# A change to a kernel

A Trainium2 kernel in Tile for eight cores. Each change is traced through the code before it is run; then its result is given, and at the end why.

## The inputs

From the reference program:

~~~python
D_MODEL = 1024
BATCH = 1
SEQ = 1024
DEPTH = 1
CHUNK = 64
HEAD_DIM = 64
EPS = 1e-6
ROPE_THETA = 10000.0
A_HEADS = 4
A_LEFT_CHUNKS = 8
A_BAND = (A_LEFT_CHUNKS + 1) * CHUNK
REL_CLIP = 128
B_HEADS = 4
IDX_HEADS = 4
IDX_DIM = 64
TOPK_MAX = 256
Q_BLOCK = 128
C_WIDTH = 512
C_BLOCKS = 8
C_BLOCK_DIM = C_WIDTH // C_BLOCKS
C_CONV = 4
LRU_C = 8.0
N_BRANCH = 3
A_WIDTH = A_HEADS * HEAD_DIM
B_WIDTH = B_HEADS * HEAD_DIM
MIX_WIDTH = A_WIDTH + B_WIDTH + C_WIDTH
D_FF = -(-8 * D_MODEL // (3 * 256)) * 256
IN_SPLITS = (A_WIDTH, A_WIDTH, A_WIDTH,
             B_WIDTH, B_WIDTH, B_WIDTH,
             IDX_HEADS * IDX_DIM, IDX_DIM, IDX_HEADS,
             C_WIDTH, C_WIDTH,
             N_BRANCH * D_MODEL)
D_IN = sum(IN_SPLITS)
kernel_name = "hybrid_chunk_attn_dsa_rglru_gated"
~~~

## The kernel

This version passes the check below.

~~~python
import numpy as np
from concourse import mybir, bass
import concourse.tile as tile
F32 = mybir.dt.float32
F16 = mybir.dt.float16
BF = mybir.dt.bfloat16
ALU = mybir.AluOpType
ACT = mybir.ActivationFunctionType
AX = mybir.AxisListType
CORES = ("core_a", "core_b", "hbm")
RG = [list(range(8))]
NEG = -1e30
NBIS = 12
def input_shard_spec():
    return {
        "x": (None, CORES, None),
        "conv_w": (None, None, CORES),
        "conv_b": (None, CORES),
        "lru_wa": (None, CORES, None, None),
        "lru_wx": (None, CORES, None, None),
        "lru_ba": (None, CORES),
        "lru_bx": (None, CORES),
        "lru_lambda": (None, CORES),
        "b_gate": (None, CORES),
    }
def _tables():
    pos = np.arange(1024, dtype=np.float32)
    inv = (1.0 / (10000.0 ** (np.arange(0, 64, 2, dtype=np.float32) / 64.0))).astype(np.float32)
    ang = pos[:, None] * inv[None, :]
    cos, sin = np.cos(ang), np.sin(ang)
    rope = np.concatenate([cos, cos, -sin, sin], axis=1).astype(np.float32)
    i = np.arange(1024)
    adm = np.where((i[None, :] // 64) <= (i[:, None] // 64), 0.0, 8.0).astype(np.float32)
    ma = np.zeros((8, 128, 640), np.float32)
    for r in range(8):
        q = 128 * r + 127 - np.arange(128)
        k = 128 * r - 512 + np.arange(640)
        d = q[:, None] // 64 - k[None, :] // 64
        ok = (d >= 0) & (d <= 8) & (k[None, :] >= 0)
        ma[r] = np.where(ok, 0.0, NEG)
    return rope, adm, ma.reshape(1024, 640)
def kernel(tc, ins, outs):
    import ml_dtypes
    from contextlib import ExitStack
    nc = tc.nc
    out = outs[0]
    bf = ml_dtypes.bfloat16
    rope_np, adm_np, ma_np = _tables()
    rope_d = nc.inline_tensor(rope_np, name="rope_tab")
    adm_d = nc.inline_tensor(adm_np.astype(bf), name="adm_tab")
    ma_d = nc.inline_tensor(ma_np.astype(bf), name="ma_tab")
    eye = np.eye(128, dtype=np.float32)
    id16_d = nc.inline_tensor(eye.astype(np.float16), name="id16_tab")
    h16_d = nc.inline_tensor(np.concatenate([2000.0 * eye, -np.triu(np.ones((128, 128), np.float32))], 1).astype(np.float16), name="h16_tab")
    idb_d = nc.inline_tensor(np.concatenate([eye, eye[:, ::-1]], 1).astype(bf), name="idb_tab")
    io8_d = nc.inline_tensor(np.tile(np.arange(1, 9, dtype=np.float32), (128, 1)), name="io8_tab")
    kr_d = nc.inline_tensor((np.arange(1, 1025, dtype=np.float32) - 2000.0)[None, :].astype(np.float16), name="kr_tab")
    V, S, PE, gp, SP = nc.vector, nc.scalar, nc.tensor, nc.gpsimd, nc.sync
    with ExitStack() as es:
        cp = es.enter_context(tc.sbuf_pool(name="const", bufs=1))
        ap_ = es.enter_context(tc.sbuf_pool(name="acts", bufs=1))
        wp = es.enter_context(tc.sbuf_pool(name="wts", bufs=12))
        dp = es.enter_context(tc.tile_pool(name="scr", bufs=1, space=bass.MemoryType.DRAM))
        pmm = es.enter_context(tc.psum_pool(name="pmm", bufs=2))
        ptr = es.enter_context(tc.psum_pool(name="ptr", bufs=2))
        psc = es.enter_context(tc.psum_pool(name="psc", bufs=2))
        def dep(a, b, sync=True):
            tc.add_manual_dep(a.ins, b.ins.name, mybir.DependencyInfo(
                mybir.DependencyClass.Sync if sync else mybir.DependencyClass.NoSync,
                mybir.DependencyReason.DATA), reason="order")
        wq = []
        def wdma(o, i, after=None):
            d = SP.dma_start(out=o, in_=i)
            if after is not None:
                dep(d, after)
            if len(wq) >= 3:
                dep(d, wq[-3])
            wq.append(d)
            return d
        def wcols(view, c0, n, after=None, nm="w"):
            t = wp.tile([128, 8, 512], BF, name=nm, tag="w")
            for k in range(0, 8, 4):
                wdma(t[:, k:k + 4, :n], view[:, k:k + 4, c0:c0 + n], after)
            return t
        fl = lambda a: a.rearrange("p a b -> p (a b)")
        kiA = cp.tile([128, 8, 128], F16, name="kiA", tag="kiA")
        hTas = [wp.tile([128, 8, 4, 128], F16, name="hTa%d" % q, tag="w") for q in range(2)]
        kvBa = wp.tile([128, 8, 512], F16, name="kvBa", tag="w")
        kAa = wp.tile([64, 8, 512], F16, name="kAa", tag="w")
        vAa = wp.tile([128, 8, 256], F16, name="vAa", tag="w")
        ycT = cp.tile([128, 4, 128], F16, name="ycT")
        gts = wp.tile([128, 24, 128], F16, name="gts", tag="w")
        gtv = gts[:].rearrange("p (r j) t -> p r j t", j=3)
        hTav = [t[:].rearrange("p r k t -> p r (k t)") for t in hTas]
        es.enter_context(tc.manual_schedule())
        cc_es = ExitStack()
        cc = cc_es.enter_context(tc.collective(
            replica_groups=RG, sems=8,
            shared_outs=[kiA[:], hTav[0], hTav[1], kvBa[:], kAa[:], vAa[:], ycT[:], gtv]))
        def send(i, dst, src, **kw):
            if not kw:
                kw = dict(repeat="R p f -> S p R f")
            inc = cc.remote_dma_broadcast_einops(dst, src, remote_sem=cc.sems[i], **kw)
            cc.wait_inc(cc.sems[i], inc, acquire=[dst])
        S.preload_act_table_set("natural_log_exp_and_others")
        x = cp.tile([128, 1024], BF, name="x")
        SP.dma_start(out=x[:], in_=ins["x"][0])
        wi = ins["w_in"][0].rearrange("(k p) c -> p k c", p=128)
        id16 = cp.tile([128, 128], F16, name="id16")
        SP.dma_start(out=id16[:], in_=id16_d[:])
        gm = cp.tile([128, 1024], BF, name="gm", tag="gmf")
        SP.dma_start(out=gm[:], in_=ins["g_mix"][0].partition_broadcast(128))
        w_idx = wcols(wi, 1536, 324)
        pid = SP.partition_id()
        ppid = PE.partition_id()
        win = [(ppid + (4 + j)) % 8 for j in range(5)]
        rope = cp.tile([128, 2, 64], F32, name="rope")
        SP.dma_start(out=rope[:], in_=rope_d[bass.ds(pid * 128, 128), :].rearrange("p (a b) -> p a b", a=2))
        gains = cp.tile([128, 5, 64], BF, name="gains")
        SP.dma_start(out=gains[:, 2, :], in_=ins["g_idx_k"][0].partition_broadcast(128))
        rbt = cp.tile([128, 2, 4], BF, name="rbt")
        rel = ins["rel_bias"][0]
        for j in range(2):
            SP.dma_start(out=rbt[:, j, :], in_=rel[:, j * 128:(j + 1) * 128].rearrange("h t -> t h"))
        rb4 = cp.tile([4, 1], BF, name="rb4")
        SP.dma_start(out=rb4[:], in_=rel[:, 256:257])
        idb = cp.tile([128, 2, 128], BF, name="idb")
        SP.dma_start(out=idb[:], in_=idb_d[:].rearrange("p (a b) -> p a b", a=2))
        w_cxy = wp.tile([128, 8, 192], BF, name="w_cxy", tag="w")
        wdma(w_cxy[:, :, 0:64], wi[:, :, bass.ds(pid * 64 + 1860, 64)])
        wdma(w_cxy[:, :, 64:128], wi[:, :, bass.ds(pid * 64 + 2372, 64)])
        w_a0 = wp.tile([128, 8, 512], BF, name="w_a0", tag="w")
        wdma(w_a0[:, 0:4, :], wi[:, 0:4, 0:512])
        prm = cp.tile([8, 128], BF, name="prm")
        eps = cp.tile([128, 1], F32, name="eps")
        gp.memset(eps[:], 1e-6)
        eps2 = cp.tile([128, 1], F32, name="eps2")
        gp.memset(eps2[:], 1e-30)
        pm = cp.tile([128, NBIS, 2], F32, name="pm")
        wid = 0.125
        for n in range(NBIS):
            gp.memset(pm[:, n, 0:1], -wid)
            gp.memset(pm[:, n, 1:2], wid)
            wid /= 2
        Tt = cp.tile([128, NBIS + 1], F32, name="Tt")
        gp.memset(Tt[:, 0:1], 0.0)
        wax = cp.tile([128, 2, 128], BF, name="wax")
        gp.memset(wax[:], 0.0)
        cxh = cp.tile([128, 516], F16, name="cxh")
        gp.memset(cxh[0:64, 0:3], 0.0)
        rev = cp.tile([4, 768], BF, name="rev")
        gp.memset(rev[:], 0.0)
        ones1 = cp.tile([1, 128], F16, name="ones1")
        gp.memset(ones1[:], 1.0)
        h16 = cp.tile([128, 1152], F16, name="h16")
        gp.memset(h16[:, 256:1152], -1.0)
        CB = cp.tile([128, 3, 64], F32, name="CB")
        SB = cp.tile([128, 3, 64], F32, name="SB")
        GA = cp.tile([128, 2, 64], F32, name="GA")
        def rope_gain(j):
            gp.tensor_tensor(out=CB[:, j, :], in0=rope[:, 0, :], in1=gains[:, j, :], op=ALU.mult)
            gp.tensor_tensor(out=SB[:, j, 0:32], in0=rope[:, 1, 0:32], in1=gains[:, j, 32:64], op=ALU.mult)
            gp.tensor_tensor(out=SB[:, j, 32:64], in0=rope[:, 1, 32:64], in1=gains[:, j, 0:32], op=ALU.mult)
            if j == 0:
                gp.tensor_scalar(out=CB[:, 0, :], in0=CB[:, 0, :], scalar1=0.125, scalar2=None, op0=ALU.mult)
                gp.tensor_scalar(out=SB[:, 0, :], in0=SB[:, 0, :], scalar1=0.125, scalar2=None, op0=ALU.mult)
        rope_gain(2)
        gp.tensor_copy(w_cxy[:, :, 128:192], w_cxy[:, :, 0:64])
        def rstd(ss, n, cnt, nm):
            l = cp.tile([128, cnt], F32, name=nm + "_l")
            S.activation(l[:], ss, ACT.Ln, scale=1.0 / n, bias=eps[:])
            r = cp.tile([128, cnt], F32, name=nm + "_r")
            S.activation(r[:], l[:], ACT.Exp, scale=-0.5)
            return r
        def transpose(src, n):
            t = ptr.tile([128, 8, 128], F16, name="tr", tag="tr")
            for j in range(n):
                PE.transpose(t[:, j, :], src(j), id16[:])
            return t
        def norm_T(src, r, g, nm):
            h = ap_.tile([128, 1024], F16, name=nm, tag="h")
            res = []
            for q in range(2):
                c = slice(q * 512, q * 512 + 512)
                V.scalar_tensor_tensor(out=h[:, c], in0=src[:, c], scalar=r[:], in1=g[:, c], op0=ALU.mult, op1=ALU.mult)
                t = transpose(lambda j: h[:, q * 512 + j * 128:q * 512 + (j + 1) * 128], 4)
                hT = cp.tile([128, 4, 128], F16, name=nm + "T%d" % q)
                (S.copy if q == 0 else V.tensor_copy)(hT[:], t[:, 0:4, :])
                res.append(hT)
            return res
        junk = ap_.tile([128, 1024], BF, name="sq", tag="jk")
        ssx = cp.tile([128, 1], F32, name="ssx")
        S.activation(junk[:], x[:], ACT.Square, accum_out=ssx[:])
        rx = rstd(ssx[:], 1024, 1, "x")
        hTq = norm_T(x, rx, gm, "h")
        def proj(w, c0, n):
            p = pmm.tile([128, 512], F32, name="mm", tag="mm")
            for k in range(8):
                PE.matmul(p[:, :n], lhsT=hTq[k // 4][:, k % 4, :], rhs=w[:, k, c0:c0 + n], start=(k == 0), stop=(k == 7))
            return p
        pk = proj(w_idx, 256, 64)
        pz = pmm.tile([128, 512], F32, name="mm", tag="mm")
        for k in range(8):
            PE.matmul(pz[:, 0:256], lhsT=hTq[k // 4][:, k % 4, :], rhs=w_idx[:, k, 0:256], start=(k == 0), stop=(k == 7))
        for k in range(8):
            PE.matmul(pz[:, 256:260], lhsT=hTq[k // 4][:, k % 4, :], rhs=w_idx[:, k, 320:324], start=(k == 0), stop=(k == 7))
        sqi = ap_.tile([128, 64], BF, name="sqi", tag="jk")
        ssk = cp.tile([128, 1], F32, name="ssk")
        kz = cp.tile([128, 64], F32, name="kz")
        V.tensor_copy(kz[:], pk[:, 0:64])
        S.activation(sqi[:], kz[:], ACT.Square, accum_out=ssk[:])
        rk = rstd(ssk[:], 64, 1, "ki")
        kA = cp.tile([128, 64], F32, name="kA")
        kB = cp.tile([128, 64], F32, name="kB")
        V.tensor_tensor(out=kB[:, 0:32], in0=kz[:, 32:64], in1=SB[:, 2, 0:32], op=ALU.mult)
        V.tensor_tensor(out=kB[:, 32:64], in0=kz[:, 0:32], in1=SB[:, 2, 32:64], op=ALU.mult)
        V.tensor_tensor(out=kA[:], in0=kz[:], in1=CB[:, 2, :], op=ALU.mult)
        V.tensor_tensor(out=kA[:], in0=kA[:], in1=kB[:], op=ALU.add)
        ki2 = cp.tile([128, 2, 64], F16, name="ki2")
        bc = lambda a, n: a.unsqueeze(1).broadcast_to([128, n, a.shape[-1]])
        V.tensor_scalar(out=ki2[:], in0=bc(kA[:], 2), scalar1=rk[:], scalar2=None, op0=ALU.mult)
        t = transpose(lambda j: fl(ki2[:]), 1)
        kiT = cp.tile([128, 128], F16, name="kiT")
        ki_done = S.copy(kiT[:], t[:, 0, :])
        send(0, kiA[:], kiT[:])
        send(1, hTav[0], fl(hTq[0][:]))
        send(2, hTav[1], fl(hTq[1][:]))
        zi = cp.tile([128, 260], F32, name="zi")
        V.tensor_copy(zi[:], pz[:, :260])
        zq = zi[:, 0:256].rearrange("p (a b) -> p a b", a=4)
        qA = cp.tile([128, 4, 64], F32, name="qA")
        qB = cp.tile([128, 4, 64], F32, name="qB")
        V.tensor_tensor(out=qA[:], in0=zq, in1=bc(rope[:, 0, :], 4), op=ALU.mult)
        V.tensor_tensor(out=qB[:, :, 0:32], in0=zq[:, :, 32:64], in1=bc(rope[:, 1, 0:32], 4), op=ALU.mult)
        V.tensor_tensor(out=qB[:, :, 32:64], in0=zq[:, :, 0:32], in1=bc(rope[:, 1, 32:64], 4), op=ALU.mult)
        qi = cp.tile([128, 256], F16, name="qi")
        V.tensor_tensor(out=qi[:].rearrange("p (a b) -> p a b", a=4), in0=qA[:], in1=qB[:], op=ALU.add)
        pr = pmm.tile([128, 512], F32, name="prb", tag="mm")
        PE.matmul(pr[:4, 0:128], lhsT=rbt[:, 1, :], rhs=idb[:, 1, :], start=True, stop=True)
        PE.matmul(pr[:4, 128:256], lhsT=rbt[:, 0, :], rhs=idb[:, 1, :], start=True, stop=True)
        rb4f = cp.tile([4, 1], F32, name="rb4f")
        S.copy(rb4f[:], rb4[:])
        S.activation(rev[:, 0:512], rev[:, 0:512], ACT.Identity, bias=rb4f[:])
        S.copy(rev[:, 512:768], pr[:4, 0:256])
        t = transpose(lambda j: qi[:, j * 128:(j + 1) * 128], 2)
        qiT = cp.tile([128, 2, 128], F16, name="qiT")
        V.tensor_copy(qiT[:], t[:, 0:2, :])
        w_ab = wp.tile([128, 8, 512], BF, name="w_ab", tag="w")
        wdma(w_a0[:, 4:8, :], wi[:, 4:8, 0:512], after=ki_done)
        for k in range(0, 8, 4):
            wdma(w_ab[:, k:k + 4, 0:256], wi[:, k:k + 4, 512:768])
        SP.dma_start(out=prm[0:4, 0:64], in_=ins["conv_w"][0])
        for j, nm in enumerate(("conv_b", "lru_ba", "lru_bx", "lru_lambda")):
            SP.dma_start(out=prm[4 + j:5 + j, 0:64], in_=ins[nm][:, :])
        bgr = cp.tile([3, 128], BF, name="bgr")
        SP.dma_start(out=bgr[:], in_=ins["b_gate"][0].rearrange("(c d) -> c d", c=3))
        SP.dma_start(out=gains[:, 3:5, :], in_=ins["qk_gain_a"][0].partition_broadcast(128))
        SP.dma_start(out=gains[:, 0:2, :], in_=ins["qk_gain_b"][0].partition_broadcast(128))
        rev_d = dp.tile([4, 768], BF, name="rev_d")
        rvw = SP.dma_start(out=rev_d[:], in_=rev[:])
        adm = cp.tile([128, 1024], BF, name="adm", tag="adm")
        wdma(adm[:], adm_d[bass.ds(pid * 128, 128), :], after=ki_done)
        mA = ap_.tile([128, 640], BF, name="mA")
        SP.dma_start(out=mA[:], in_=ma_d[bass.ds(pid * 128, 128), :])
        HM = ap_.tile([128, 4, 640], BF, name="HM", tag="HM")
        src = rev_d[:, 0:640]
        src = bass.AP(src.tensor, src.offset, [[1, 128], [768, 4], [1, 640]])
        rd = SP.dma_start(out=HM[:], in_=src)
        dep(rd, rvw)
        for g, nm in enumerate(("lru_wa", "lru_wx")):
            for q in range(2):
                SP.dma_start(out=wax[64 * q:64 * q + 64, g, 64 * q:64 * q + 64], in_=ins[nm][0, 0])
        w_g = wp.tile([128, 8, 384], BF, name="w_g", tag="w")
        for k in range(0, 8, 4):
            wdma(w_g[:, k:k + 4, :], wi[:, k:k + 4, bass.ds(pid * 384 + 2884, 384)])
        w_b0 = wcols(wi, 768, 512)
        for k in range(0, 8, 4):
            wdma(w_ab[:, k:k + 4, 256:512], wi[:, k:k + 4, 1280:1536])
        wdma(h16[:, 0:256], h16_d[:])
        krow = ap_.tile([1, 1024], F16, name="krow", tag="sel")
        SP.dma_start(out=krow[:], in_=kr_d[:])
        io8 = cp.tile([128, 8], F32, name="io8")
        SP.dma_start(out=io8[:], in_=io8_d[:])
        acc = ap_.tile([128, 1024], F32, name="acc", tag="acc")
        def i_scores(hh, outs_):
            b0 = 64 * (hh % 2)
            for c in range(2):
                PE.matmul(outs_[c], lhsT=qiT[b0:b0 + 64, hh // 2, :],
                          rhs=kiA[b0:b0 + 64, c * 4:(c + 1) * 4, :], start=True, stop=True)
        sc0 = psc.tile([128, 1024], F32, name="sc", tag="sc")
        sc1 = psc.tile([128, 1024], F32, name="sc", tag="sc")
        sc2 = [ptr.tile([128, 512], F32, name="sch", tag="tr") for _ in range(2)]
        i_scores(0, [sc0[:, 0:512], sc0[:, 512:1024]])
        i_scores(1, [sc1[:, 0:512], sc1[:, 512:1024]])
        i_scores(2, [t_[:] for t_ in sc2])
        sc3 = psc.tile([128, 1024], F32, name="sc", tag="sc")
        i_scores(3, [sc3[:, 0:512], sc3[:, 512:1024]])
        wsc = lambda hh: zi[:, 256 + hh:257 + hh]
        V.tensor_scalar(out=acc[:], in0=sc0[:], scalar1=0.0, scalar2=wsc(0), op0=ALU.max, op1=ALU.mult)
        for hh, ps in ((1, [sc1[:]]), (2, [t_[:] for t_ in sc2]), (3, [sc3[:]])):
            rl = ap_.tile([128, 1024], F32, name="rl", tag="rl", bufs=2)
            n_ = 1024 // len(ps)
            for q, p_ in enumerate(ps):
                S.activation(rl[:, q * n_:(q + 1) * n_], p_, ACT.Relu)
            V.scalar_tensor_tensor(out=acc[:], in0=rl[:], scalar=wsc(hh), in1=acc[:], op0=ALU.mult, op1=ALU.add)
        gp.tensor_copy(prm[:, 64:128], prm[:, 0:64])
        pq = pmm.tile([128, 512], F32, name="pq", tag="mm")
        PE.matmul(pq[:, 0:8], lhsT=prm[:], rhs=idb[:8, 0, 0:8], start=True, stop=True)
        PE.matmul(pq[:, 8:11], lhsT=bgr[:], rhs=idb[:3, 0, 0:3], start=True, stop=True)
        smp = cp.tile([128, 11], F32, name="smp")
        S.copy(smp[:], pq[:, 0:11])
        smf = cp.tile([128, 16], F32, name="smf")
        S.activation(smf[:, 5:6], smp[:, 7:8], ACT.Abs)
        S.activation(smf[:, 6:7], smf[:, 5:6], ACT.Exp, scale=-1.0)
        S.activation(smf[:, 7:8], smf[:, 6:7], ACT.Ln, bias=1.0)
        gp.tensor_scalar(out=smf[:, 1:3], in0=smp[:, 5:7], scalar1=0.5, scalar2=None, op0=ALU.mult)
        gp.tensor_scalar(out=smf[:, 8:11], in0=smp[:, 8:11], scalar1=0.5, scalar2=None, op0=ALU.mult)
        sp = smf[:, 3:4]
        gp.tensor_scalar(out=smf[:, 4:5], in0=smp[:, 7:8], scalar1=-1.0, scalar2=0.0, op0=ALU.mult, op1=ALU.max)
        gp.tensor_tensor(out=sp, in0=smf[:, 4:5], in1=smf[:, 7:8], op=ALU.add)
        cc2 = cp.tile([128, 2], F32, name="cc2")
        gp.tensor_scalar(out=cc2[:, 0:1], in0=sp, scalar1=4.0, scalar2=None, op0=ALU.mult)
        gp.tensor_scalar(out=cc2[:, 1:2], in0=sp, scalar1=-4.0, scalar2=None, op0=ALU.mult)
        gp.tensor_scalar(out=GA[:, 0, :], in0=gains[:, 3, :], scalar1=0.125, scalar2=None, op0=ALU.mult)
        gp.tensor_copy(GA[:, 1, :], gains[:, 4, :])
        dw = cp.tile([128, 4, 128], F16, name="dw")
        for j in range(4):
            gp.tensor_scalar(out=dw[:, j, :], in0=id16[:], scalar1=smp[:, j:j + 1], scalar2=None, op0=ALU.mult)
        rope_gain(0)
        rope_gain(1)
        def qk_stats(pzz, nm):
            z = ap_.tile([128, 8, 64], F32, name="z" + nm, tag="zqk", bufs=2)
            S.copy(fl(z[:]), pzz[:, :512])
            sq = ap_.tile([128, 8, 64], F32, name="sq" + nm, tag="sqqk", bufs=2)
            S.activation(sq[:], z[:], ACT.Square)
            return z, sq
        v4 = lambda a: a.rearrange("p (g n) d -> p g n d", g=2)
        h4 = lambda a: a.unsqueeze(1).broadcast_to([128, 4, a.shape[-1]])
        pza = proj(w_a0, 0, 512)
        za, sqa = qk_stats(pza, "a")
        pzv = proj(w_ab, 0, 256)
        vA_ = cp.tile([128, 256], F16, name="vA_")
        S.copy(vA_[:], pzv[:, :256])
        nz = ap_.tile([128, 1024], F16, name="nz", tag="P", bufs=2)
        S.activation(nz[:], acc[:], ACT.Sign)
        eq0 = ap_.tile([128, 1024], F16, name="eq0", tag="P", bufs=2)
        S.activation(eq0[:], nz[:], ACT.Square)
        pA = pmm.tile([128, 512], F32, name="pA", tag="mm")
        pB = pmm.tile([128, 512], F32, name="pB", tag="mm")
        def cxy(ks):
            for p_, c0, r0 in ((pA, 0, 0), (pB, 64, 4)):
                for k in ks:
                    PE.matmul(p_[:], lhsT=w_cxy[:, k, c0:c0 + 128], rhs=hTas[k // 4][:, r0:r0 + 4, k % 4, :],
                              start=(k == 0), stop=(k == 7))
        cxy(range(0, 4))
        cxy(range(4, 8))
        tk = cp.tile([128, 16], F32, name="tk")
        V.tensor_reduce(out=tk[:, 0:1], in_=acc[:], axis=AX.X, op=ALU.max, apply_absolute_value=True)
        V.tensor_scalar(out=tk[:, 1:2], in0=tk[:, 0:1], scalar1=1e-30, scalar2=4.0, op0=ALU.max, op1=ALU.mult)
        V.reciprocal(tk[:, 2:3], tk[:, 1:2])
        ssa = cp.tile([128, 8], F32, name="ssa")
        V.tensor_reduce(out=ssa[:], in_=sqa[:], axis=AX.X, op=ALU.add)
        s16 = ap_.tile([128, 1024], F16, name="s16", tag="s16")
        V.scalar_tensor_tensor(out=s16[:], in0=acc[:], scalar=tk[:, 2:3], in1=adm[:], op0=ALU.mult, op1=ALU.subtract)
        s32 = ap_.tile([128, 1024], F32, name="s32")
        ra = rstd(ssa[:], 64, 8, "a")
        S.activation(s32[:], acc[:], ACT.Copy, scale=tk[:, 2:3])
        qka = ap_.tile([128, 8, 64], F16, name="qka", tag="qk16", bufs=2)
        for g in (1, 0):
            c = slice(4 * g, 4 * g + 4)
            gp.tensor_tensor(out=za[:, c, :], in0=za[:, c, :], in1=ra[:, c].unsqueeze(2).broadcast_to([128, 4, 64]), op=ALU.mult)
            gp.tensor_tensor(out=qka[:, c, :], in0=za[:, c, :], in1=h4(GA[:, g, :]), op=ALU.mult)
        C = cp.tile([128, NBIS], F32, name="C")
        LH = cp.tile([128, NBIS, 2], F32, name="LH")
        jk = ap_.tile([128, 1024], BF, name="jk", tag="jk")
        def bisect(n):
            V.tensor_scalar(out=jk[:], in0=s16[:], scalar1=Tt[:, n:n + 1], scalar2=-255.5, op0=ALU.is_ge, op1=ALU.add,
                            accum_out=C[:, n:n + 1])
            V.tensor_tensor(out=LH[:, n, :], in0=pm[:, n, :], in1=Tt[:, n:n + 1].broadcast_to([128, 2]), op=ALU.add)
            V.scalar_tensor_tensor(out=Tt[:, n + 1:n + 2], in0=C[:, n:n + 1], scalar=LH[:, n, 0:1], in1=LH[:, n, 1:2],
                                   op0=ALU.max, op1=ALU.min)
        for n in range(0, 9):
            bisect(n)
        cyt = cp.tile([128, 512], F16, name="cyt")
        S.copy(cxh[0:64, 3:515], pA[0:64, :])
        S.copy(cxh[64:128, 0:3], pA[0:64, 509:512])
        S.copy(cyt[0:64, :], pA[64:128, :])
        qkaf = fl(qka[:])
        t = ptr.tile([128, 8, 128], F16, name="tr", tag="tr")
        for j in range(4):
            PE.transpose(t[0:64, j, :], qkaf[:, 256 + j * 64:256 + (j + 1) * 64], id16[:])
        kaT = cp.tile([64, 4, 128], F16, name="kaT")
        S.copy(kaT[:], t[0:64, 0:4, :])
        S.copy(cxh[64:128, 3:515], pB[64:128, :])
        S.copy(cyt[64:128, :], pB[0:64, :])
        send(4, kAa[:], fl(kaT[:]))
        send(7, vAa[:], vA_[:])
        t = ptr.tile([128, 512], F32, name="trq", tag="tr")
        for j in range(4):
            PE.matmul(t[0:64, j * 128:(j + 1) * 128], lhsT=qkaf[:, j * 64:(j + 1) * 64], rhs=idb[:, 1, :], start=True, stop=True)
        qaT = cp.tile([64, 4, 128], F16, name="qaT")
        S.copy(fl(qaT[:]), t[0:64, :])
        eT = transpose(lambda j: eq0[:, j * 128:(j + 1) * 128], 8)
        eqT = ap_.tile([128, 8, 128], F16, name="eqT", tag="PT", bufs=2)
        S.copy(eqT[:], eT[:])
        gp.tensor_tensor(out=s32[:], in0=s32[:], in1=adm[:], op=ALU.subtract)
        for hh in range(4):
            gp.tensor_tensor(out=HM[:, hh, :], in0=HM[:, hh, :], in1=mA[:], op=ALU.add)
        pu = pmm.tile([128, 512], F32, name="pu", tag="mm")
        for j in range(4):
            PE.matmul(pu[:], lhsT=dw[:, j, :], rhs=cxh[:, j:j + 512], start=(j == 0), stop=(j == 3))
        u = ap_.tile([128, 512], F16, name="u")
        S.activation(u[:], pu[:], ACT.Identity, bias=smp[:, 4:5])
        g1 = ap_.tile([128, 512], F32, name="g1")
        S.activation(g1[:], cyt[:], ACT.Square)
        gp.tensor_scalar(out=g1[:], in0=g1[:], scalar1=0.044715, scalar2=1.0, op0=ALU.mult, op1=ALU.add)
        gp.tensor_tensor(out=g1[:], in0=g1[:], in1=cyt[:], op=ALU.mult)
        pzk = psc.tile([128, 1024], F32, name="pzk", tag="sc")
        for c in range(2):
            cs = slice(c * 512, (c + 1) * 512)
            PE.matmul(pzk[:, cs], lhsT=h16[:, 0:128], rhs=eq0[:, cs], start=True, stop=False)
            PE.matmul(pzk[:, cs], lhsT=ones1[:], rhs=krow[:, cs], start=False, stop=False)
            for i in range(4 * c + 4):
                lo = max(i * 128, c * 512)
                PE.matmul(pzk[:, lo:(c + 1) * 512], lhsT=eqT[:, i, :], rhs=h16[:, 128 + lo - i * 128:128 + (c + 1) * 512 - i * 128],
                          start=False, stop=(i == 4 * c + 3))
        zk = ap_.tile([128, 1024], F16, name="zk")
        S.copy(zk[:], pzk[:])
        gown = wp.tile([128, 3, 1024], F16, name="gown", tag="w")
        def gate(jj, th_):
            p = pmm.tile([128, 512], F32, name="pgt", tag="mm")
            for k in range(8):
                PE.matmul(p[:], lhsT=w_g[:, k, jj * 128:(jj + 1) * 128], rhs=hTas[k // 4][:, 4 * th_:4 * th_ + 4, k % 4, :],
                          start=(k == 0), stop=(k == 7))
            def fin():
                S.activation(gown[:, jj, th_ * 512:(th_ + 1) * 512], p[:], ACT.Tanh, scale=0.5, bias=smf[:, 8 + jj:9 + jj])
            return fin
        def gate_one(jj):
            gp.tensor_scalar(out=gown[:, jj, :], in0=gown[:, jj, :], scalar1=1.0, scalar2=None, op0=ALU.add)
        g_ = gate(0, 0)
        g_()
        pgs = []
        for g in range(2):
            pg = pmm.tile([128, 512], F32, name="pg", tag="mm")
            PE.matmul(pg[:], lhsT=wax[:, g, :], rhs=u[:], start=True, stop=True)
            pgs.append(pg)
        rr = ap_.tile([128, 512], F32, name="rr")
        S.activation(rr[:], pgs[0][:], ACT.Tanh, bias=smf[:, 1:2], scale=0.5)
        ii = ap_.tile([128, 512], F32, name="ii")
        S.activation(ii[:], pgs[1][:], ACT.Tanh, bias=smf[:, 2:3], scale=0.5)
        ty = ap_.tile([128, 512], F32, name="ty")
        S.activation(ty[:], rr[:], ACT.Tanh, bias=cc2[:, 0:1], scale=cc2[:, 0:1])
        aa = rr
        S.activation(aa[:], rr[:], ACT.Exp, bias=cc2[:, 1:2], scale=cc2[:, 1:2])
        t1 = ap_.tile([128, 512], F32, name="t1")
        S.activation(t1[:], aa[:], ACT.Square)
        g_ = gate(0, 1)
        g_()
        pzb = proj(w_b0, 0, 512)
        kvB = cp.tile([128, 512], F16, name="kvB")
        zb, sqb = qk_stats(pzb, "b")
        pzv = proj(w_ab, 256, 256)
        S.copy(kvB[:, 256:512], pzv[:, :256])
        gp.tensor_scalar(out=t1[:], in0=t1[:], scalar1=1.0, scalar2=None, op0=ALU.add)
        gp.tensor_tensor(out=t1[:], in0=t1[:], in1=ty[:], op=ALU.mult)
        gp.tensor_scalar(out=ii[:], in0=ii[:], scalar1=1.0, scalar2=0.5, op0=ALU.add, op1=ALU.mult)
        gp.tensor_tensor(out=ii[:], in0=ii[:], in1=u[:], op=ALU.mult)
        S.activation(g1[:], g1[:], ACT.Tanh, scale=0.7978845608028654)
        S.preload_act_table_set("natural_log_exp_and_others")
        ssb = cp.tile([128, 8], F32, name="ssb")
        V.tensor_reduce(out=ssb[:], in_=sqb[:], axis=AX.X, op=ALU.add)
        rb = rstd(ssb[:], 64, 8, "b")
        S.activation(t1[:], t1[:], ACT.Ln, bias=eps2[:])
        S.activation(t1[:], t1[:], ACT.Exp, scale=0.5)
        A = ap_.tile([128, 8, 64], F32, name="bA", tag="qkA")
        B = ap_.tile([128, 8, 64], F32, name="bB", tag="qkB")
        qkb = ap_.tile([128, 8, 64], F16, name="qkb", tag="qk16", bufs=2)
        for g in (1, 0):
            c = slice(4 * g, 4 * g + 4)
            gp.tensor_tensor(out=A[:, c, :], in0=zb[:, c, :], in1=h4(CB[:, g, :]), op=ALU.mult)
            gp.tensor_tensor(out=B[:, c, 0:32], in0=zb[:, c, 32:64], in1=h4(SB[:, g, 0:32]), op=ALU.mult)
            gp.tensor_tensor(out=B[:, c, 32:64], in0=zb[:, c, 0:32], in1=h4(SB[:, g, 32:64]), op=ALU.mult)
            gp.tensor_tensor(out=A[:, c, :], in0=A[:, c, :], in1=B[:, c, :], op=ALU.add)
            gp.tensor_tensor(out=qkb[:, c, :], in0=A[:, c, :], in1=rb[:, c].unsqueeze(2).broadcast_to([128, 4, 64]), op=ALU.mult)
        for n in range(9, NBIS):
            bisect(n)
        hi = tk[:, 3:4]
        V.tensor_scalar(out=hi, in0=Tt[:, NBIS:NBIS + 1], scalar1=2 * wid, scalar2=None, op0=ALU.add)
        yrow = cp.tile([128, 2, 256], F16, name="yrow")
        yT = cp.tile([128, 2, 2, 128], F16, name="yT")
        st = cp.tile([128, 2, 4, 4], F32, name="st")
        def a_scores(hh):
            ps = psc.tile([128, 1024], F32, name="sc", tag="sc")
            for s in range(5):
                PE.matmul(ps[:, s * 128:(s + 1) * 128], lhsT=qaT[:, hh, :],
                          rhs=kAa[:, bass.ds(win[s], 1), hh * 128:(hh + 1) * 128], start=True, stop=True)
            return ps
        def b_scores(hh):
            ps = psc.tile([128, 1024], F32, name="sc", tag="sc")
            b0 = 64 * (hh % 2)
            for c in range(2):
                PE.matmul(ps[:, c * 512:(c + 1) * 512], lhsT=qbT[b0:b0 + 64, hh // 2, :],
                          rhs=kvBa[b0:b0 + 64, c * 4:(c + 1) * 4, (hh // 2) * 128:(hh // 2 + 1) * 128],
                          start=True, stop=True)
            return ps
        def sm_max(ps, ncol, br, hh):
            m_ = ap_.tile([128, 1024], F32, name="ms", tag="rl", bufs=2)
            V.tensor_tensor_reduce(out=m_[:, :ncol], in0=ps[:, :ncol], in1=(HM[:, hh, :] if br == 0 else sel[:]),
                                   scale=-1.0, scalar=1e38, op0=ALU.add, op1=ALU.min, accum_out=st[:, br, hh, 0:1])
            return m_
        def sm_exp(m_, ncol, br, hh):
            P = ap_.tile([128, 1024], F16, name="P", tag="P", bufs=2)
            S.activation(P[:, :ncol], m_[:, :ncol], ACT.Exp, bias=st[:, br, hh, 0:1], scale=-1.0, accum_out=st[:, br, hh, 1:2])
            return P
        def sm_T(P, nb):
            return transpose(lambda j: P[:, j * 128:(j + 1) * 128], nb)
        def sm_evac(t, nb, dve):
            PT = ap_.tile([128, 8, 128], F16, name="PT", tag="PT", bufs=2)
            if dve:
                h2 = (nb + 1) // 2
                V.tensor_copy(PT[:, :h2, :], t[:, :h2, :])
                S.copy(PT[:, h2:nb, :], t[:, h2:nb, :])
            else:
                S.copy(PT[:, :nb, :], t[:, :nb, :])
            return PT
        def sm_pv(PT, nb, br, hh, vsl, dve, po=None):
            if po is None:
                po = pmm.tile([128, 512], F32, name="po", tag="mm")
            for j in range(nb):
                PE.matmul(po[:, :64], lhsT=PT[:, j, :], rhs=vsl(j), start=(j == 0), stop=(j == nb - 1))
            V.reciprocal(st[:, br, hh, 2:3], st[:, br, hh, 1:2])
            if dve:
                V.tensor_scalar(out=yrow[:, br, hh * 64:(hh + 1) * 64], in0=po[:, :64], scalar1=st[:, br, hh, 2:3],
                                scalar2=None, op0=ALU.mult)
            else:
                S.activation(yrow[:, br, hh * 64:(hh + 1) * 64], po[:, :64], ACT.Copy, scale=st[:, br, hh, 2:3])
        def y_transpose(br):
            if br == 0:
                t = ptr.tile([128, 4, 128], F32, name="tr0", tag="tr")
                for j in range(2):
                    PE.matmul(t[:, j, :], lhsT=yrow[:, 0, j * 128:(j + 1) * 128], rhs=idb[:, 1, :], start=True, stop=True)
            else:
                t = transpose(lambda j: yrow[:, br, j * 128:(j + 1) * 128], 2)
            V.tensor_copy(yT[:, br], t[:, 0:2, :])
        qkf = fl(qkb[:])
        t = transpose(lambda j: qkf[:, 256 + j * 128:256 + (j + 1) * 128], 2)
        S.copy(kvB[:, 0:256], fl(t[:, 0:2, :]))
        send(3, kvBa[:], kvB[:])
        vA = lambda hh: (lambda j: vAa[:, bass.ds(win[j], 1), hh * 64:(hh + 1) * 64])
        gate_one(0)
        pss = {0: a_scores(0), 1: a_scores(1)}
        ms, Ps = {}, {}
        ub = ap_.tile([128, 1024], F32, name="ub", tag="acc")
        V.scalar_tensor_tensor(out=ub[:], in0=s16[:], scalar=hi, in1=s32[:], op0=ALU.is_ge, op1=ALU.subtract, reverse1=True)
        ms[0] = sm_max(pss[0], 640, 0, 0)
        ms[1] = sm_max(pss[1], 640, 0, 1)
        g_ = gate(1, 0)
        g_()
        Ps[0] = sm_exp(ms[0], 640, 0, 0)
        Ps[1] = sm_exp(ms[1], 640, 0, 1)
        t = transpose(lambda j: qkf[:, j * 128:(j + 1) * 128], 2)
        qbT = cp.tile([128, 2, 128], F16, name="qbT")
        S.copy(qbT[:], t[:, 0:2, :])
        gp.tensor_tensor(out=ii[:], in0=ii[:], in1=t1[:], op=ALU.mult)
        gp.tensor_scalar(out=g1[:], in0=g1[:], scalar1=1.0, scalar2=0.5, op0=ALU.add, op1=ALU.mult)
        gp.tensor_tensor(out=g1[:], in0=g1[:], in1=cyt[:], op=ALU.mult)
        Cn = cp.tile([128, 2, NBIS], F32, name="Cn")
        m8 = cp.tile([128, 8], F32, name="m8")
        j8 = cp.tile([128, 8], F32, name="j8")
        gtm = ap_.tile([128, 1024], BF, name="gtm", tag="s16")
        sel = ap_.tile([128, 1024], BF, name="sel", tag="sel")
        th = tk[:, 8:9]
        e0 = tk[:, 9:10]
        def fin1():
            V.tensor_scalar(out=Cn[:, 0, :], in0=C[:], scalar1=255.5, scalar2=None, op0=ALU.add)
            V.scalar_tensor_tensor(out=Cn[:, 1, :], in0=C[:], scalar=0.0, in1=Cn[:, 0, :], op0=ALU.is_lt, op1=ALU.mult)
            V.max(out=m8[:], in_=ub[:])
            V.tensor_reduce(out=tk[:, 4:5], in_=Cn[:, 1, :], axis=AX.X, op=ALU.max)
            V.tensor_scalar(out=tk[:, 5:6], in0=tk[:, 4:5], scalar1=-1.0, scalar2=256.0, op0=ALU.mult, op1=ALU.add)
            V.tensor_scalar(out=tk[:, 6:7], in0=tk[:, 5:6], scalar1=8.0, scalar2=None, op0=ALU.min)
            V.scalar_tensor_tensor(out=j8[:], in0=io8[:], scalar=tk[:, 6:7], in1=m8[:], op0=ALU.is_equal, op1=ALU.mult,
                                   accum_out=tk[:, 7:8])
        def fin2():
            V.tensor_scalar(out=th, in0=tk[:, 7:8], scalar1=-2.0, scalar2=None, op0=ALU.max)
            V.tensor_scalar(out=e0, in0=th, scalar1=0.0, scalar2=None, op0=ALU.is_equal)
            V.tensor_scalar(out=j8[:], in0=m8[:], scalar1=th, scalar2=None, op0=ALU.is_gt, op1=ALU.add, accum_out=tk[:, 11:12])
            V.scalar_tensor_tensor(out=tk[:, 10:11], in0=e0, scalar=1e-30, in1=th, op0=ALU.mult, op1=ALU.add)
            V.scalar_tensor_tensor(out=tk[:, 12:13], in0=tk[:, 5:6], scalar=tk[:, 11:12], in1=e0, op0=ALU.subtract, op1=ALU.mult)
        def fin3():
            V.tensor_scalar(out=gtm[:], in0=s32[:], scalar1=tk[:, 10:11], scalar2=NEG, op0=ALU.is_lt, op1=ALU.mult)
            V.tensor_scalar(out=tk[:, 13:14], in0=tk[:, 12:13], scalar1=-2000.0, scalar2=None, op0=ALU.add)
            zs = ap_.tile([128, 1024], BF, name="zs", tag="jk")
            V.tensor_scalar(out=zs[:], in0=zk[:], scalar1=tk[:, 13:14], scalar2=NEG, op0=ALU.is_gt, op1=ALU.mult)
            V.tensor_tensor(out=sel[:], in0=gtm[:], in1=zs[:], op=ALU.max)
        pss[2] = a_scores(2)
        pss[3] = a_scores(3)
        fin1()
        g_ = gate(1, 1)
        g_()
        gate_one(1)
        ms[2] = sm_max(pss[2], 640, 0, 2)
        ms[3] = sm_max(pss[3], 640, 0, 3)
        fin2()
        fin3()
        poA = psc.tile([128, 4, 256], F32, name="poA", tag="sc")
        def a_head(hh):
            t = sm_T(Ps[hh], 5)
            PT = sm_evac(t, 5, False)
            if hh + 2 < 4:
                Ps[hh + 2] = sm_exp(ms[hh + 2], 640, 0, hh + 2)
            sm_pv(PT, 5, 0, hh, vA(hh), False, poA[:, hh, :])
        a_head(0)
        g_ = gate(2, 0)
        a_head(1)
        g_()
        g_ = gate(2, 1)
        g_()
        gate_one(2)
        send(6, gtv, gown[:], rearrange="R p j (S t) -> S p R j t", sizes={"S": 8})
        a_head(2)
        a_head(3)
        wbr = ins["w_branch"][0]
        wba = wp.tile([128, 4, 1024], BF, name="wba", tag="w")
        wdma(wba[:], wbr[0:512, :].rearrange("(k p) c -> p k c", p=128))
        wbc = wp.tile([128, 4, 1024], BF, name="wbc", tag="w")
        wdma(wbc[:], wbr[512:1024, :].rearrange("(p j) c -> p j c", j=4))
        wo = ins["w_out"][0].rearrange("(k p) c -> p k c", p=128)
        wos = [wcols(wo, hf * 512, 512) for hf in range(2)]
        gf = cp.tile([128, 1024], BF, name="gf", tag="gmf")
        SP.dma_start(out=gf[:], in_=ins["g_ffn"][0].partition_broadcast(128))
        hs = ap_.tile([128, 512], F32, name="hs")
        ini = cp.tile([128, 1], F32, name="ini")
        yc = ap_.tile([64, 1024], F16, name="yc")
        mg = ap_.tile([128, 8, 128], F32, name="mg", tag="acc")
        mgT = cp.tile([128, 8, 128], F16, name="mgT", tag="kiA")
        srcs = {0: (wba, 0, 2, lambda k: yT[:, 0, k, :]), 2: (wbc, 0, 4, lambda k: ycT[:, k, :]), 1: (wba, 2, 2, lambda k: yT[:, 1, k, :])}
        def br_mm(b, hf):
            w, k0, nk, rh = srcs[b]
            p = pmm.tile([128, 4, 128], F32, name="mmT", tag="mm")
            for j in range(4):
                d0 = hf * 512 + j * 128
                for k in range(nk):
                    PE.matmul(p[:, j, :], lhsT=w[:, k0 + k, d0:d0 + 128], rhs=rh(k), start=(k == 0), stop=(k == nk - 1))
            return p
        gg = lambda b, hf: fl(gts[:, b * 8 + hf * 4:b * 8 + (hf + 1) * 4, :])
        def base_merge(b, hf):
            mo = fl(mg[:, hf * 4:(hf + 1) * 4, :])
            p = br_mm(b, hf)
            ev = ap_.tile([128, 512], F16, name="ev", tag="sqqk", bufs=2)
            S.copy(ev[:], fl(p[:]))
            if b == 0:
                gp.tensor_tensor(out=mo, in0=gg(b, hf), in1=ev[:], op=ALU.mult)
            else:
                tm = ap_.tile([128, 512], F32, name="tm", tag="zqk", bufs=2)
                gp.tensor_tensor(out=tm[:], in0=gg(b, hf), in1=ev[:], op=ALU.mult)
                gp.tensor_tensor(out=mo, in0=mo, in1=tm[:], op=ALU.add)
        vB = lambda hh: (lambda j: kvBa[:, j, 256 + hh * 64:256 + (hh + 1) * 64])
        pss = {0: b_scores(0), 1: b_scores(1)}
        y_transpose(0)
        base_merge(0, 0)
        base_merge(0, 1)
        ms[0] = sm_max(pss[0], 1024, 1, 0)
        ms[1] = sm_max(pss[1], 1024, 1, 1)
        pss[2] = b_scores(2)
        pss[3] = b_scores(3)
        Ps[0] = sm_exp(ms[0], 1024, 1, 0)
        Ps[1] = sm_exp(ms[1], 1024, 1, 1)
        V.tensor_tensor_scan(out=hs[0:64, :], data0=aa[0:64, :], data1=ii[0:64, :], initial=0.0, op0=ALU.mult, op1=ALU.add)
        ms[2] = sm_max(pss[2], 1024, 1, 2)
        V.tensor_copy(ini[64:128, :], hs[0:64, 511:512])
        V.tensor_tensor_scan(out=hs[64:128, :], data0=aa[64:128, :], data1=ii[64:128, :], initial=ini[64:128, :],
                             op0=ALU.mult, op1=ALU.add)
        gp.tensor_tensor(out=yc[:, 0:512], in0=g1[0:64, :], in1=hs[0:64, :], op=ALU.mult)
        gp.tensor_tensor(out=yc[:, 512:1024], in0=g1[64:128, :], in1=hs[64:128, :], op=ALU.mult)
        send(5, ycT[:], yc[:], rearrange="R (a j) (S t) -> S (R a) j t", sizes={"j": 4, "S": 8})
        tT = {}
        for hh in range(4):
            tT[hh] = sm_T(Ps[hh], 8)
            PT = sm_evac(tT[hh], 8, hh > 1)
            if hh == 0:
                ms[3] = sm_max(pss[3], 1024, 1, 3)
            if hh + 2 < 4:
                Ps[hh + 2] = sm_exp(ms[hh + 2], 1024, 1, hh + 2)
            sm_pv(PT, 8, 1, hh, vB(hh), True)
        base_merge(2, 0)
        base_merge(2, 1)
        y_transpose(1)
        px = psc.tile([128, 1024], F32, name="px", tag="sc")
        for hf in range(2):
            mo = fl(mg[:, hf * 4:(hf + 1) * 4, :])
            p = br_mm(1, hf)
            tm = ap_.tile([128, 512], F32, name="tm", tag="zqk", bufs=2)
            V.tensor_tensor(out=tm[:], in0=gg(1, hf), in1=fl(p[:]), op=ALU.mult)
            V.tensor_tensor(out=fl(mgT[:, hf * 4:(hf + 1) * 4, :]), in0=mo, in1=tm[:], op=ALU.add)
        x2 = cp.tile([128, 1024], F32, name="x2")
        for k in range(8):
            for hf in range(2):
                PE.matmul(px[:, hf * 512:(hf + 1) * 512], lhsT=mgT[:, k, :], rhs=wos[hf][:, k, :], start=(k == 0), stop=(k == 7))
        ss2 = cp.tile([128, 4], F32, name="ss2")
        junk = ap_.tile([128, 1024], BF, name="sq2", tag="jk")
        for hf in range(2):
            c = slice(hf * 512, hf * 512 + 512)
            V.scalar_tensor_tensor(out=x2[:, c], in0=px[:, c], scalar=0.5, in1=x[:, c], op0=ALU.mult, op1=ALU.add)
            S.activation(junk[:, c], x2[:, c], ACT.Square, accum_out=ss2[:, hf:hf + 1])
        V.tensor_tensor(out=ss2[:, 2:3], in0=ss2[:, 0:1], in1=ss2[:, 1:2], op=ALU.add)
        rx2 = rstd(ss2[:, 2:3], 1024, 1, "x2")
        h2T = norm_T(x2, rx2, gf, "h2")
        wfi = ins["w_ffn_in"][0].rearrange("(k p) c -> p k c", p=128)
        actT = ap_.tile([128, 22, 128], BF, name="actT", tag="HM")
        for b in range(11):
            w = wp.tile([128, 8, 2, 256], BF, name="wf", tag="w")
            for g in range(2):
                wdma(w[:, :, g, :], wfi[:, :, g * 2816 + b * 256:g * 2816 + (b + 1) * 256])
            p = pmm.tile([128, 4, 128], F32, name="mmT", tag="mm")
            for g in range(2):
                for j in range(2):
                    for k in range(8):
                        PE.matmul(p[:, g * 2 + j, :], lhsT=w[:, k, g, j * 128:(j + 1) * 128], rhs=h2T[k // 4][:, k % 4, :],
                                  start=(k == 0), stop=(k == 7))
            pf = fl(p[:])
            tm = ap_.tile([128, 256], F32, name="ft", tag="sqqk", bufs=2)
            S.activation(tm[:], pf[:, 0:256], ACT.Tanh, scale=0.5)
            V.scalar_tensor_tensor(out=tm[:], in0=tm[:], scalar=1.0, in1=pf[:, 0:256], op0=ALU.add, op1=ALU.mult)
            V.tensor_tensor(out=fl(actT[:, 2 * b:2 * b + 2, :]), in0=tm[:], in1=pf[:, 256:512], op=ALU.mult)
        wfo = ins["w_ffn_out"][0].rearrange("(k p) c -> p k c", p=128)
        wfos = []
        for b in range(6):
            nk = 4 if b < 5 else 2
            w = wp.tile([128, 4, 1024], BF, name="wfo", tag="w")
            wdma(w[:, :nk, :], wfo[:, 4 * b:4 * b + nk, :])
            wfos.append(w)
        yo = cp.tile([128, 1024], BF, name="yo", tag="adm")
        cc_es.close()
        p = psc.tile([128, 1024], F32, name="py", tag="sc")
        yas = [wp.tile([128, 8, 512], BF, name="ya", tag="w") for _ in range(2)]
        outv = out[0].rearrange("(r p) c -> p r c", p=128)
        with tc.collective(replica_groups=RG, shared_outs=[t[:] for t in yas], sems=4) as c2:
            for q in range(4):
                c = slice(q * 256, q * 256 + 256)
                for k in range(22):
                    PE.matmul(p[:, c], lhsT=actT[:, k, :], rhs=wfos[k // 4][:, k % 4, c], start=(k == 0), stop=(k == 21))
                V.scalar_tensor_tensor(out=yo[:, c], in0=p[:, c], scalar=0.5, in1=x2[:, c], op0=ALU.mult, op1=ALU.add)
                dst = yas[q // 2][:, :, (q % 2) * 256:(q % 2) * 256 + 256]
                inc = c2.remote_dma_broadcast_einops(dst, yo[:, c], remote_sem=c2.sems[q], repeat="R p f -> S p R f")
                c2.wait_inc(c2.sems[q], inc, acquire=[dst])
                SP.dma_start(out=outv[:, :, c], in_=dst)
~~~

## The check

Each version is built for the chip and then run in the instruction-level simulator with its race detector on. The run must end, and the outputs must be finite and agree with the reference within bounds. A version can fail by a data race, a semaphore race, a deadlock, NaN or inf, wrong values, a read of memory that it has not written, or a refusal by the build. The simulator fills memory that was never written with NaN and refuses most reads of bytes that still belong to an earlier tile. Tile gives a tile its slot at its first write; tiles of one tag take their slots in the order in which the code first writes them, while other ready work may be reordered; a deadlock over slots is found when the kernel is built. The race detector takes semaphore waits and drains, with what follows from them, as order. Queue order serves between TensorE's matmuls and transposes, except in the row-tile case below; on another engine it does not order a compute instruction's write after an earlier compute instruction's read, whatever the distance. It also counts as data races, when nothing orders them, two engines on one PSUM bank and 32-partition quadrant, reads included; two matmuls from different row tiles of one tiling mode into one bank and quadrant; and two Pool instructions in which different Q7 cores both read or both write the same 16 partitions, the cores being counted from each operand's start partition. A wait on an engine's compute instruction covers its earlier compute instructions. Most reads of SBUF or PSUM bytes last written under another tensor's name are refused, padding included.

## Change 1, to the kernel above

~~~diff
--- before.py
+++ after.py
@@ -130,7 +130,8 @@
         wdma(w_cxy[:, :, 0:64], wi[:, :, bass.ds(pid * 64 + 1860, 64)])
         wdma(w_cxy[:, :, 64:128], wi[:, :, bass.ds(pid * 64 + 2372, 64)])
         w_a0 = wp.tile([128, 8, 512], BF, name="w_a0", tag="w")
-        wdma(w_a0[:, 0:4, :], wi[:, 0:4, 0:512])
+        for k in range(0, 8, 4):
+            wdma(w_a0[:, k:k + 4, :], wi[:, k:k + 4, 0:512])
         prm = cp.tile([8, 128], BF, name="prm")
         eps = cp.tile([128, 1], F32, name="eps")
         gp.memset(eps[:], 1e-6)
@@ -245,28 +246,30 @@
         t = transpose(lambda j: qi[:, j * 128:(j + 1) * 128], 2)
         qiT = cp.tile([128, 2, 128], F16, name="qiT")
         V.tensor_copy(qiT[:], t[:, 0:2, :])
-        w_ab = wp.tile([128, 8, 512], BF, name="w_ab", tag="w")
-        wdma(w_a0[:, 4:8, :], wi[:, 4:8, 0:512], after=ki_done)
-        for k in range(0, 8, 4):
-            wdma(w_ab[:, k:k + 4, 0:256], wi[:, k:k + 4, 512:768])
+        adm = cp.tile([128, 1024], BF, name="adm", tag="adm")
+        wdma(adm[:], adm_d[bass.ds(pid * 128, 128), :], after=ki_done)
+        SP.dma_start(out=gains[:, 3:5, :], in_=ins["qk_gain_a"][0].partition_broadcast(128))
+        rev_d = dp.tile([4, 768], BF, name="rev_d")
+        rvw = SP.dma_start(out=rev_d[:], in_=rev[:])
         SP.dma_start(out=prm[0:4, 0:64], in_=ins["conv_w"][0])
         for j, nm in enumerate(("conv_b", "lru_ba", "lru_bx", "lru_lambda")):
             SP.dma_start(out=prm[4 + j:5 + j, 0:64], in_=ins[nm][:, :])
-        bgr = cp.tile([3, 128], BF, name="bgr")
-        SP.dma_start(out=bgr[:], in_=ins["b_gate"][0].rearrange("(c d) -> c d", c=3))
-        SP.dma_start(out=gains[:, 3:5, :], in_=ins["qk_gain_a"][0].partition_broadcast(128))
-        SP.dma_start(out=gains[:, 0:2, :], in_=ins["qk_gain_b"][0].partition_broadcast(128))
-        rev_d = dp.tile([4, 768], BF, name="rev_d")
-        rvw = SP.dma_start(out=rev_d[:], in_=rev[:])
-        adm = cp.tile([128, 1024], BF, name="adm", tag="adm")
-        wdma(adm[:], adm_d[bass.ds(pid * 128, 128), :], after=ki_done)
-        mA = ap_.tile([128, 640], BF, name="mA")
-        SP.dma_start(out=mA[:], in_=ma_d[bass.ds(pid * 128, 128), :])
+        w_ab = wp.tile([128, 8, 512], BF, name="w_ab", tag="w")
+        for k in range(0, 8, 4):
+            wdma(w_ab[:, k:k + 4, 0:256], wi[:, k:k + 4, 512:768])
         HM = ap_.tile([128, 4, 640], BF, name="HM", tag="HM")
         src = rev_d[:, 0:640]
         src = bass.AP(src.tensor, src.offset, [[1, 128], [768, 4], [1, 640]])
         rd = SP.dma_start(out=HM[:], in_=src)
         dep(rd, rvw)
+        bgr = cp.tile([3, 128], BF, name="bgr")
+        SP.dma_start(out=bgr[:], in_=ins["b_gate"][0].rearrange("(c d) -> c d", c=3))
+        wdma(h16[:, 0:256], h16_d[:])
+        krow = ap_.tile([1, 1024], F16, name="krow", tag="sel")
+        SP.dma_start(out=krow[:], in_=kr_d[:])
+        mA = ap_.tile([128, 640], BF, name="mA")
+        SP.dma_start(out=mA[:], in_=ma_d[bass.ds(pid * 128, 128), :])
+        SP.dma_start(out=gains[:, 0:2, :], in_=ins["qk_gain_b"][0].partition_broadcast(128))
         for g, nm in enumerate(("lru_wa", "lru_wx")):
             for q in range(2):
                 SP.dma_start(out=wax[64 * q:64 * q + 64, g, 64 * q:64 * q + 64], in_=ins[nm][0, 0])
@@ -276,9 +279,6 @@
         w_b0 = wcols(wi, 768, 512)
         for k in range(0, 8, 4):
             wdma(w_ab[:, k:k + 4, 256:512], wi[:, k:k + 4, 1280:1536])
-        wdma(h16[:, 0:256], h16_d[:])
-        krow = ap_.tile([1, 1024], F16, name="krow", tag="sel")
-        SP.dma_start(out=krow[:], in_=kr_d[:])
         io8 = cp.tile([128, 8], F32, name="io8")
         SP.dma_start(out=io8[:], in_=io8_d[:])
         acc = ap_.tile([128, 1024], F32, name="acc", tag="acc")
@@ -303,31 +303,9 @@
             for q, p_ in enumerate(ps):
                 S.activation(rl[:, q * n_:(q + 1) * n_], p_, ACT.Relu)
             V.scalar_tensor_tensor(out=acc[:], in0=rl[:], scalar=wsc(hh), in1=acc[:], op0=ALU.mult, op1=ALU.add)
-        gp.tensor_copy(prm[:, 64:128], prm[:, 0:64])
-        pq = pmm.tile([128, 512], F32, name="pq", tag="mm")
-        PE.matmul(pq[:, 0:8], lhsT=prm[:], rhs=idb[:8, 0, 0:8], start=True, stop=True)
-        PE.matmul(pq[:, 8:11], lhsT=bgr[:], rhs=idb[:3, 0, 0:3], start=True, stop=True)
-        smp = cp.tile([128, 11], F32, name="smp")
-        S.copy(smp[:], pq[:, 0:11])
-        smf = cp.tile([128, 16], F32, name="smf")
-        S.activation(smf[:, 5:6], smp[:, 7:8], ACT.Abs)
-        S.activation(smf[:, 6:7], smf[:, 5:6], ACT.Exp, scale=-1.0)
-        S.activation(smf[:, 7:8], smf[:, 6:7], ACT.Ln, bias=1.0)
-        gp.tensor_scalar(out=smf[:, 1:3], in0=smp[:, 5:7], scalar1=0.5, scalar2=None, op0=ALU.mult)
-        gp.tensor_scalar(out=smf[:, 8:11], in0=smp[:, 8:11], scalar1=0.5, scalar2=None, op0=ALU.mult)
-        sp = smf[:, 3:4]
-        gp.tensor_scalar(out=smf[:, 4:5], in0=smp[:, 7:8], scalar1=-1.0, scalar2=0.0, op0=ALU.mult, op1=ALU.max)
-        gp.tensor_tensor(out=sp, in0=smf[:, 4:5], in1=smf[:, 7:8], op=ALU.add)
-        cc2 = cp.tile([128, 2], F32, name="cc2")
-        gp.tensor_scalar(out=cc2[:, 0:1], in0=sp, scalar1=4.0, scalar2=None, op0=ALU.mult)
-        gp.tensor_scalar(out=cc2[:, 1:2], in0=sp, scalar1=-4.0, scalar2=None, op0=ALU.mult)
         gp.tensor_scalar(out=GA[:, 0, :], in0=gains[:, 3, :], scalar1=0.125, scalar2=None, op0=ALU.mult)
         gp.tensor_copy(GA[:, 1, :], gains[:, 4, :])
-        dw = cp.tile([128, 4, 128], F16, name="dw")
-        for j in range(4):
-            gp.tensor_scalar(out=dw[:, j, :], in0=id16[:], scalar1=smp[:, j:j + 1], scalar2=None, op0=ALU.mult)
-        rope_gain(0)
-        rope_gain(1)
+        gp.tensor_copy(prm[:, 64:128], prm[:, 0:64])
         def qk_stats(pzz, nm):
             z = ap_.tile([128, 8, 64], F32, name="z" + nm, tag="zqk", bufs=2)
             S.copy(fl(z[:]), pzz[:, :512])
@@ -338,9 +316,6 @@
         h4 = lambda a: a.unsqueeze(1).broadcast_to([128, 4, a.shape[-1]])
         pza = proj(w_a0, 0, 512)
         za, sqa = qk_stats(pza, "a")
-        pzv = proj(w_ab, 0, 256)
-        vA_ = cp.tile([128, 256], F16, name="vA_")
-        S.copy(vA_[:], pzv[:, :256])
         nz = ap_.tile([128, 1024], F16, name="nz", tag="P", bufs=2)
         S.activation(nz[:], acc[:], ACT.Sign)
         eq0 = ap_.tile([128, 1024], F16, name="eq0", tag="P", bufs=2)
@@ -354,6 +329,18 @@
                               start=(k == 0), stop=(k == 7))
         cxy(range(0, 4))
         cxy(range(4, 8))
+        pq = ptr.tile([128, 512], F32, name="pq", tag="tr")
+        PE.matmul(pq[:, 0:8], lhsT=prm[:], rhs=idb[:8, 0, 0:8], start=True, stop=True)
+        PE.matmul(pq[:, 8:11], lhsT=bgr[:], rhs=idb[:3, 0, 0:3], start=True, stop=True)
+        smp = cp.tile([128, 11], F32, name="smp")
+        S.copy(smp[:], pq[:, 0:11])
+        smf = cp.tile([128, 16], F32, name="smf")
+        S.activation(smf[:, 5:6], smp[:, 7:8], ACT.Abs)
+        S.activation(smf[:, 6:7], smf[:, 5:6], ACT.Exp, scale=-1.0)
+        S.activation(smf[:, 7:8], smf[:, 6:7], ACT.Ln, bias=1.0)
+        dw = cp.tile([128, 4, 128], F16, name="dw")
+        for j in range(4):
+            S.activation(dw[:, j, :], id16[:], ACT.Copy, scale=smp[:, j:j + 1])
         tk = cp.tile([128, 16], F32, name="tk")
         V.tensor_reduce(out=tk[:, 0:1], in_=acc[:], axis=AX.X, op=ALU.max, apply_absolute_value=True)
         V.tensor_scalar(out=tk[:, 1:2], in0=tk[:, 0:1], scalar1=1e-30, scalar2=4.0, op0=ALU.max, op1=ALU.mult)
@@ -381,6 +368,16 @@
                                    op0=ALU.max, op1=ALU.min)
         for n in range(0, 9):
             bisect(n)
+        gp.tensor_scalar(out=smf[:, 1:3], in0=smp[:, 5:7], scalar1=0.5, scalar2=None, op0=ALU.mult)
+        gp.tensor_scalar(out=smf[:, 8:11], in0=smp[:, 8:11], scalar1=0.5, scalar2=None, op0=ALU.mult)
+        sp = smf[:, 3:4]
+        gp.tensor_scalar(out=smf[:, 4:5], in0=smp[:, 7:8], scalar1=-1.0, scalar2=0.0, op0=ALU.mult, op1=ALU.max)
+        gp.tensor_tensor(out=sp, in0=smf[:, 4:5], in1=smf[:, 7:8], op=ALU.add)
+        cc2 = cp.tile([128, 2], F32, name="cc2")
+        gp.tensor_scalar(out=cc2[:, 0:1], in0=sp, scalar1=4.0, scalar2=None, op0=ALU.mult)
+        gp.tensor_scalar(out=cc2[:, 1:2], in0=sp, scalar1=-4.0, scalar2=None, op0=ALU.mult)
+        rope_gain(0)
+        rope_gain(1)
         cyt = cp.tile([128, 512], F16, name="cyt")
         S.copy(cxh[0:64, 3:515], pA[0:64, :])
         S.copy(cxh[64:128, 0:3], pA[0:64, 509:512])
@@ -394,6 +391,9 @@
         S.copy(cxh[64:128, 3:515], pB[64:128, :])
         S.copy(cyt[64:128, :], pB[0:64, :])
         send(4, kAa[:], fl(kaT[:]))
+        pzv = proj(w_ab, 0, 256)
+        vA_ = cp.tile([128, 256], F16, name="vA_")
+        S.copy(vA_[:], pzv[:, :256])
         send(7, vAa[:], vA_[:])
         t = ptr.tile([128, 512], F32, name="trq", tag="tr")
         for j in range(4):
~~~

### Trace

1. Hunks in order.
- `w_a0` (tag "w"): both 4-k halves are loaded at once; the second no longer carries `after=ki_done`.
- SP queue: `adm`, `gains[:, 3:5]`, `rev_d`, `prm`, `w_ab`, `HM`, `bgr`, `h16`, `krow`, `mA`, `gains[:, 0:2]` are permuted.
- The old `h16`/`krow` loads are removed further down.
- The `pq`/`smp`/`smf`/`cc2`/`dw`/`rope_gain` block is taken out; `GA` and the `prm` copy stay.
- First `pzv`/`vA_` is taken out there.
- `pq` returns after `cxy` in `ptr` tag "tr" (was `pmm` "mm"); `dw` moves from Pool to ScalarE.
- Pool's `smf`, `cc2`, `rope_gain(0)`, `rope_gain(1)` return after the nine bisections.
- `pzv`/`vA_` return between `send(4)` and `send(7)`.

2. `w_a0`. The loop gives k=0 then k=4, slices 0:4 and 4:8, so all eight k are written before `proj(w_a0, 0, 512)`. The tile is first written here as before. `wdma` still chains each transfer to `wq[-3]`, always an earlier entry on SP. Dropping `ki_done` removes only a delay, since nothing else uses those bytes.

3. Can SP wait in a circle? `adm` waits for `ki_done`, which needs `x`, `w_idx`, `gm`, `id16`, `rope` and `gains[:, 2]`, all issued earlier on SP. `rvw` needs `S.copy(rev[:, 512:768], pr...)` and the `S.activation` on `rev[:, 0:512]`, whose inputs `rbt`, `idb`, `rb4` are also issued earlier; the `rev` memset is early on Pool. No wait there needs a later SP load.

4. Does the `HM` load still follow the write of `rev_d`? The hand-built pattern might not be tracked, but `dep(rd, rvw)` with sync=True is kept. The Trainium skill says a dependent DMA must wait on the first one's completion semaphore; that edge supplies it. The pattern reaches 127 + 639 = 766, inside a row of 768.

5. Moved loads and their readers. `prm` rows 0:4 and 4..7 precede `gp.tensor_copy(prm[:, 64:128], ...)`; `bgr` precedes `pq`; `gains[:, 3:5]` precedes `GA`; `gains[:, 0:2]` precedes `rope_gain(0)`. `h16` and `krow` precede `pzk`. `krow` is still the first tile of tag "sel". Each has a writer under its own name.

6. Tag "w", 12 slots. Six exchange tiles, then `w_idx`, `w_cxy`, `w_a0`, `w_ab`, `w_g`, `w_b0`: first writes remain in this order and fill 12. `gown` comes thirteenth and can take a tile finished earlier, such as `w_idx`. No order changed.

7. Tag "mm", two slots: pk 0, pz 1, prb 0, pza 1, pA 0, pB 1, pzv 0, pu 1. Does `pzv` wait for something behind it? Its slot is freed by the ScalarE reads of `pA` into `cxh` and `cyt`, all written above it. `pu` needs `pB`, freed by `S.copy(cyt[64:128, :], pB[0:64, :])`, also above. `pA` needs `prb`, read by the `rev` copy. No cycle.

8. Tag "tr", two slots: the two `sc2` halves, then `pq` 0, the `kaT` tile 1, `trq` 0, `eT` 1. `pq` waits for the first `sc2` Relu, `kaT` for the second, `trq` for `S.copy(smp[:], pq[:, 0:11])`. All releases precede their takers. The `pq` tile is 2 KiB, as the tag's others are, so eight banks still hold (2 + 2 + 4).

9. Within `pq`, both matmuls have start=True on columns 0:8 and 8:11. The PSUM page says first_mm clears bits, not data, and neither group accumulates further. K=8 and K=3 both start at partition 0, so the row tile is not split between positions.

10. `S.activation(dw[:, j, :], id16[:], ACT.Copy, scale=smp[:, j:j + 1])`: is this operand legal? A [128,1] fp32 SBUF scale is a per-partition pointer operand, which the ScalarE page allows, and id16 times scale gives the same diagonal. The RAW on `smp` within ScalarE needs a semaphore, which Tile generates. `dw` is complete before `pu`.

11. Pool. `smf[:, 1:3]`, `8:11`, `4:5`, `3:4` and `cc2` are written before the Tanh and Exp that read them; ScalarE has written 7:8 earlier. `CB`/`SB` columns 0 and 1 come before `A`, `B`. All operands start at partition 0, so core mapping agrees.

12. If sends or their waits block Pool, could `send(7)` stall? `vA_` needs PE after the `kaT` transposes, whose Pool products `qka` are above, and `w_ab` from SP. Nothing needs Pool work after `send(4)`. Which queue runs the wait is not printed, but the order 4 then 7 is kept on every core.

13. Forecast: no fault found. The riskiest new access is `pq` in tag "tr"; the Relu reads of `sc2` before it and `S.copy(smp[:], pq[:, 0:11])` before `trq` close it. The version should pass.

Verdict before the run: it passes the check (chance of passing: 90 in 100).

### Result

The version passed the check.

## Why change 1 passed

A near version deadlocked:

~~~text
concourse.bass_interp.DeadlockException: Deadlock detected!
Tile pq_405 (needed by I-406, InstMatmult from kernel.py::333) is waiting for a slot of tag 'mm' of pool 'pmm' (bufs=2); all of that tag's slots are held by pA_387, pB_388.
If the tiles on a line above must be live at the same time, raise bufs= for their tag or give some of them another tag.
Core 0, ins I-407, InstMatmult from kernel.py::334 deadlocked waiting for instruction I-406, InstMatmult from kernel.py::333 to start in instruction I-407
Core 0, ins I-409, InstTensorCopy from kernel.py::336 deadlocked waiting for instruction I-407, InstMatmult from kernel.py::334 to complete in instruction I-409
[cut]
~~~

From that version to this one:

~~~diff
--- before.py
+++ after.py
@@ -330,5 +330,5 @@
         cxy(range(0, 4))
         cxy(range(4, 8))
-        pq = pmm.tile([128, 512], F32, name="pq", tag="mm")
+        pq = ptr.tile([128, 512], F32, name="pq", tag="tr")
         PE.matmul(pq[:, 0:8], lhsT=prm[:], rhs=idb[:8, 0, 0:8], start=True, stop=True)
         PE.matmul(pq[:, 8:11], lhsT=bgr[:], rhs=idb[:3, 0, 0:3], start=True, stop=True)
~~~

The riskiest point is where `pq` now stands: after `cxy`, while `pA` and `pB` are both unread.

In the near version `pq` was a tile of tag "mm", which has two slots. The message says both were "held by pA_387, pB_388", and the first `pq` matmul, I-406, waits for one. Those tiles are released only by the copies into `cxh` and `cyt`. These are written further down on ScalarE, behind `S.copy(smp[:], pq[:, 0:11])` (I-409, at kernel.py::336). Under `tc.manual_schedule()` that copy stays ahead of them, and it needs `pq`. So the slot waits for copies that wait for the slot.

`pq = ptr.tile([128, 512], F32, name="pq", tag="tr")` breaks the circle. Its slot comes from the first `sc2` half, read by a Relu already issued on ScalarE. `kaT`'s tile takes the second half's slot, and `trq` takes the slot of `pq` after the `smp` copy.

In the earlier passing kernel `pq` had tag "mm" too, but stood before `pza`; the `zi` copy of `pz` freed its slot.

The rule comes from the message and the code: under `tc.manual_schedule()` a tile's slot must be releasable by work that stands ahead, on its own engine, of whatever there waits for that slot. The deadlock was found in the build, so no program reached a chip.

The trace in hindsight. The forecast was right. Step 8 decided it: the "tr" sequence has `pq` after the `sc2` halves and before `kaT`, `trq` and `eT`, each taker after its release, and 2 + 2 + 4 banks make 8. Step 7's "mm" order, pk to pu, recounts as eight tiles alternating over two slots. Step 11 is loosely worded: `smf` 4:5 and 3:4 are read by Pool itself on the way to `cc2`, not by a Tanh or Exp.

Step 6 rested on an unprinted point: when the six exchange tiles take their "w" slots, since the printed sends write some of them after `w_b0`. Step 12 left open which queue runs the wait; by default `cc.wait_inc` executes nothing and holds no engine, so that doubt closes. The pass shows that the slot order of tags "mm" and "tr" makes no cycle in this build.

To carry over. When a short-lived PSUM tile is moved under `tc.manual_schedule()`, list the tiles that hold its tag's slots at the new place. Check that the reads releasing one stand ahead, on their engine, of the moved tile's own reader.
